# A change to a kernel

A Trainium2 kernel in raw Bass. Each change is traced through the code before it is run; then its result is given, and at the end why.

## The inputs

From the reference program:

~~~python
D_MODEL = 2048
BATCH = 1
SEQ = 256
DEPTH = 1
N_BRANCH = 4
BRANCH_W = 1024
POOL_W = BRANCH_W
POOL_WINDOWS = (2, 4, 8, 16)
POOL_GROUPS = len(POOL_WINDOWS)
POOL_GW = POOL_W // POOL_GROUPS
SGU_W = BRANCH_W
SGU_HEADS = 8
SGU_HD = SGU_W // SGU_HEADS
CHUNK = 128
N_Q_HEADS = 16
N_KV_HEADS = 2
Q_PER_KV = N_Q_HEADS // N_KV_HEADS
HEAD_DIM = 64
ATTN_W = N_Q_HEADS * HEAD_DIM
KV_W = N_KV_HEADS * HEAD_DIM
WINDOW = 128
BLOCK = 128
NUM_BUCKETS = 32
MAX_DISTANCE = 128
CONV_W = BRANCH_W
CONV_K = 31
ALPHA = (2 * DEPTH) ** 0.25
BETA = (8 * DEPTH) ** -0.25
LN_EPS = 1e-5
IN_SPLITS = (POOL_W, POOL_W,
             SGU_W, SGU_W, SGU_W,
             ATTN_W, KV_W, KV_W, ATTN_W,
             2 * CONV_W, CONV_W,
             N_BRANCH * D_MODEL)
D_IN = sum(IN_SPLITS)
SPLIT_POINTS = [int(p) for p in np.cumsum(IN_SPLITS)[:-1]]
MEM_LEN = 256
EPS = 1e-6
NEG = -1e30
BIG = 1e30
NSA_HEADS = 8
NSA_KV_HEADS = 2
NSA_GROUP = NSA_HEADS // NSA_KV_HEADS
NSA_DK = 128
def setup_inputs(seed=0):
    out = dict(first_inputs(seed))
    for name, value in second_inputs(seed + 1).items():
        if name != "x":
            out[name + "_2"] = value
    return out
def setup_inputs(seed=0):
    import zlib
    import numpy as np
    out = dict(_drawn_inputs(seed))
    spreads = {}
    factors = {'pool_scale': 5.426,
     'sgu_ln_g': 8.0,
     'sgu_ln_b': 8.0,
     'sgu_b': 4.556,
     'attn_sinks': 8.0,
     'rel_bias': 4.983,
     'conv_b': 8.0,
     'conv_ln_g': 6.306,
     'conv_ln_b': 6.868,
     'g_q_2': 3.012,
     'g_kc_2': 7.906,
     'g_ks_2': 5.666,
     'g_kw_2': 5.455,
     'b_gk_2': 3.682,
     'g_gla_out_2': 3.175,
     'g_cross_2': 8.0,
     'g_mem_2': 8.0,
     'g_cq_2': 8.0,
     'g_ck_2': 8.0,
     'g_ffn_2': 8.0}
    for name, (base, spread) in spreads.items():
        noise = np.random.default_rng([zlib.crc32(name.encode()), seed]).standard_normal(out[name].shape)
        drawn = base * np.exp(spread * noise) if base else spread * noise
        out[name] = jnp.asarray(drawn.astype(out[name].dtype))
    for name, factor in factors.items():
        out[name] = (out[name] * factor).astype(out[name].dtype)
    return out
~~~

## The kernel

This version passes the check below. Parts that the changes do not touch are left out, as marked.

~~~python
import math
from contextlib import ExitStack
import concourse.bass as bass
import numpy as np
from concourse import mybir
F32 = mybir.dt.float32
F32R = mybir.dt.float32r
ALU = mybir.AluOpType
ACT = mybir.ActivationFunctionType
AX = mybir.AxisListType.X
P = 128
NT = 2
D = 2048
KB = 1024
NR = 5
NH = 4
ALPHA = 2.0 ** 0.25
LN_EPS = 1e-5
RMS_EPS = 1e-6
BRANCH = 1024
NEG = -1e30
COLS = [range(0, 4), range(4, 9), range(9, 16)]
SLOPES = [2.0 ** -(h + 1) for h in range(8)]
def offsets(sizes):
    at, out = 0, {}
    for name, n in sizes:
        out[name] = (at, at + n)
        at += n
    return out, at
PP, PP_N = offsets([("conv_w", 248), ("conv_b", 8), ("sgu_b", 8), ("g_mix", 16), ("g_mem", 16), ("g_cross", 16),
# ... lines 31 to 33 left out
CC, CC_N = offsets([("ident", 128), ("upper", 256), ("sel", 144), ("diag", 128), ("anyvis", 2), ("cmp", 240),
# ... lines 35 to 45 left out
    def __init__(self, sem):
        self.sem, self.value, self.when = sem, 0, {}
def due(tok):
    if tok is None:
        return 0.0
    if isinstance(tok, list):
        return max([due(x) for x in tok] + [0.0])
    return tok[0].when.get(tok[1], 0.0)
class Lane:
    def __init__(self, engine, sem, cost):
        self.engine, self.count, self.waited = engine, Count(sem), {}
        self.now, self.cost = 0.0, cost
    def wait(self, *tokens):
        for tok in tokens:
            if tok is None:
                continue
            if isinstance(tok, list):
                self.wait(*tok)
                continue
            count, value = tok
            self.now = max(self.now, due(tok) + 0.1)
            if self.waited.get(count, 0) < value:
                self.waited[count] = value
                self.engine.wait_ge(count.sem, value)
    def do(self, fn, *tokens, cost=None):
        self.wait(*tokens)
        self.count.value += 1
        self.now += cost or self.cost
        self.count.when[self.count.value] = self.now
        fn(self.engine).then_inc(self.count.sem, 1)
        return (self.count, self.count.value)
    def then(self, fn, *tokens):
        return self.do(fn, self.last(), *tokens)
    def silent(self, fn, cost=None):
        self.now += cost or self.cost
        fn(self.engine)
    def last(self):
        return (self.count, self.count.value)
    def dma(self, out, in_, count, *tokens):
        self.wait(*tokens)
        count.value += 16
        self.engine.dma_start(out, in_).then_inc(count.sem, 16)
        return (count, count.value)
def build(nc, dr, out):
    ctx = ExitStack()
    with ctx:
        body(nc, dr, out, ctx)
def body(nc, dr, out, ctx):
    def sem(name):
        return ctx.enter_context(nc.semaphore(name))
# ... lines 96 to 99 left out
    def region(name, kib):
        where[name] = cursor[0]
        cursor[0] += int(kib * KB)
# ... lines 103 to 126 left out
    def at(reg, shape, dt=F32, off=0, name=None):
        names[0] += 1
        return nc.alloc_sbuf_tensor_at(name or f"t{names[0]}_{reg}", [P] + list(shape), dt, offset=where[reg] + int(off))
# ... lines 130 to 133 left out
    cc = at("cc", [CC_N])
    def par(name, a=0, b=None):
        lo, hi = PP[name]
        return pp[:, lo + a:(hi if b is None else lo + b)]
    def con(name, a=0, b=None):
        lo, hi = CC[name]
        return cc[:, lo + a:(hi if b is None else lo + b)]
    ident = con("ident")
    banks = [ctx.enter_context(nc.psum_tensor(f"ps{i}", [P, 512], F32)) for i in range(8)]
    V = Lane(nc.vector, sem("s_dve"), 0.3)
    S = Lane(nc.scalar, sem("s_act"), 0.4)
    T = Lane(nc.tensor, sem("s_pe"), 0.25)
    SP = Lane(nc.sync, sem("s_sp"), 0.0)
    def ready(*toks):
        while max([due(x) for x in toks]) > T.now - 0.6:
            yield
    raw_landed = [Count(sem(f"s_raw{i}")) for i in range(NR)]
    n_loads = [0]
    def load(dst, src, *tokens):
        n_loads[0] += 1
        return SP.dma(dst, src, Count(sem(f"s_load{n_loads[0]}")), *tokens)
    bg_free = {b: None for b in (4, 5, 6, 7)}
    flags = {}
    last_use = {}
    st = at("st", [128])
    class Chain:
        def __init__(self, pool, ring):
            self.pool, self.turn, self.tok = pool, 0, None
            self.lo, self.n, self.at = ring[0], ring[1], 0
        def start(self):
            self.tok = [V.last(), S.last(), T.last()]
        def bank(self):
            b = self.pool[self.turn % len(self.pool)]
            self.turn += 1
            T.wait(bg_free[b])
            return b
        def freed(self):
            return bg_free[self.pool[self.turn % len(self.pool)]]
        def stat(self, n):
            if self.at + n > self.n:
                self.at = 0
            a = self.lo + self.at
            self.at += n
            return st[:, a:a + n]
        def v(self, *fns, after=None, n=None):
            V.wait(self.tok, after)
            for fn in fns:
                tok = V.do(fn, cost=None if n is None else 0.07 + n / 960)
            self.tok = tok
            return tok
        def s(self, *fns, after=None, n=None):
            S.wait(self.tok, after)
            for fn in fns:
                tok = S.do(fn, cost=None if n is None else 0.2 + n / 1400)
            self.tok = tok
            return tok
        def pe(self, fns, after=None):
            T.wait(self.tok, after)
            for fn in fns[:-1]:
                T.silent(fn)
            self.tok = T.do(fns[-1])
            return self.tok
    class Operand:
        def __init__(self, reg, kts, off=0):
            self.hi = at(reg, [kts, 256], F32R, off)
            self.lo = at(reg, [kts, 256], F32R, off + kts * 1024)
            self.ready = [None] * kts
    def split_into(op, kt, n, src, tok, scale=1.0, scales=None, behind=None):
        if scales is None:
            a = S.do(lambda e: e.activation(op.hi[:, kt:kt + n, :], src, ACT.Copy, scale=scale), tok, behind)
            b = V.do(lambda e: e.scalar_tensor_tensor(out=op.lo[:, kt:kt + n, :], in0=src, scalar=scale,
                                                      in1=op.hi[:, kt:kt + n, :].bitcast(F32), op0=ALU.mult,
                                                      op1=ALU.subtract), a, behind)
        else:
            for k in range(n):
                sc = scales(kt + k)
                a = S.do(lambda e, k=k, sc=sc: e.activation(op.hi[:, kt + k, :], src[:, k, :], ACT.Copy, scale=sc),
                         tok, behind)
            for k in range(n):
                sc = scales(kt + k)
                b = V.do(lambda e, k=k, sc=sc: e.scalar_tensor_tensor(
                    out=op.lo[:, kt + k, :], in0=src[:, k, :], scalar=sc, in1=op.hi[:, kt + k, :].bitcast(F32),
                    op0=ALU.mult, op1=ALU.subtract), a, behind)
        for k in range(n):
            op.ready[kt + k] = b
        return b
    def turn_start(c, kt, src, tok):
        b = c.bank()
        ps = banks[b][:].rearrange("p (k n) -> p k n", k=2)
        T.wait(tok)
        for k in range(2):
            for t in range(NT):
                fn = lambda e, k=k, t=t: e.transpose(ps[:, k, t * P:(t + 1) * P], src(t, kt + k), ident)
                if k == 1 and t == 1:
                    got = T.do(fn)
                else:
                    T.silent(fn)
        return b, ps, got
    def turn_seq(c, op, kts, src, tok, scale=1.0, scales=None, behind=None):
        def finish():
            k0, b, ps, got = pend.pop()
            c.tok = bg_free[b] = split_into(op, k0, 2, ps, got, scale, scales, behind)
        pend = []
        for kt in kts:
            if len(c.pool) == 1 and pend:
                finish()
            yield from ready(tok, *[bg_free[b] for b in c.pool if len(c.pool) == 1])
            pend.insert(0, (kt,) + turn_start(c, kt, src, tok))
            if len(pend) > 1:
                finish()
# ... lines 244 to 246 left out
    def unit(name, w, n, kts, op, use, rows=None, need=(), k0=0):
        u = dict(name=name, w=w, n=n, kts=kts, op=op, use=use, rows=rows, index=len(units),
                 need=need, k0=k0)
        per = w.shape[2]
        assert kts % per == 0 and per * n <= 1024, (name, kts, per, n)
        for c in range(kts // per):
            chunks.append((u, c, per))
        units.append(u)
    raw_free = {}
    sent = [0]
# ... lines 257 to 259 left out
    def pump(most=10 ** 6):
        while sent[0] < min(most, len(chunks)) and (sent[0] < NR or sent[0] - NR in raw_free):
            d = sent[0]
            u, c, per = chunks[d]
            n = per * u["n"]
            tok = SP.dma(raw[:, d % NR, 0:n], u["w"][c].rearrange("p k n -> p (k n)"), raw_landed[d % NR],
                         raw_free.get(d - NR))
            ch_split[d] = ("raw", tok)
            sent[0] += 1
# ... lines 269 to 287 left out
    def pe_chunk(d):
# ... lines 289 to 316 left out
        for t in range(NT):
# ... lines 318 to 320 left out
            for k in range(per):
                kt = c * per + k
                for j, (x, w) in enumerate(((op.hi, h), (op.lo, h), (op.hi, l))):
# ... lines 324 to 326 left out
                    if k == per - 1 and j == 2:
                        toks.append(T.do(fn, cost=n / 2400.0))
                    else:
                        T.silent(fn, n / 2400.0)
# ... lines 331 to 335 left out
    def inverse_rms(c, x, scratch, r, r3, width, after=None):
        n = int(np.prod(x.shape[1:]))
        c.v(lambda e: e.tensor_tensor(scratch, x, x, ALU.mult), after=after, n=n)
        c.v(lambda e: e.tensor_reduce(r3, scratch, AX, ALU.add), n=n)
        c.v(lambda e: e.tensor_scalar(r, r, 1.0 / width, RMS_EPS, ALU.mult, ALU.add), n=8)
        c.s(lambda e: e.activation(r, r, ACT.Sqrt), n=1800)
        return c.v(lambda e: e.reciprocal(r, r), n=8)
    def norm(c, x, scratch, after=None, extra=None):
        rows, lead, width = x.shape[0], list(x.shape[1:-1]), x.shape[-1]
        n = int(np.prod(lead))
        r = c.stat(n)[0:rows, :]
        r3 = r if len(lead) == 1 else r.rearrange("p (a b) -> p a b", a=lead[0])
        inverse_rms(c, x, scratch, r, r3, width, after)
        c.v(lambda e: e.tensor_tensor(x, x, r3.unsqueeze(len(lead) + 1).to_broadcast([rows] + lead + [width]),
                                      ALU.mult), n=n * width)
        return c.tok
    def root(c, r, eps):
        c.v(lambda e: e.tensor_scalar(r, r, eps, None, ALU.add), n=8)
        c.s(lambda e: e.activation(r, r, ACT.Sqrt), n=1800)
        return c.v(lambda e: e.reciprocal(r, r), n=8)
    def turn_start_in_place(c, buf, col, tok):
        b = c.bank()
        T.wait(tok)
        for k in range(2):
            for t in range(NT):
                fn = lambda e, k=k, t=t: e.transpose(banks[b][:, k * 256 + t * P:k * 256 + (t + 1) * P],
                                                     buf[:, t, col + k * P:col + (k + 1) * P], ident)
                got = T.do(fn) if (k and t) else T.silent(fn)
        return b, got
    def turn_in_place(c, jobs):
        def finish():
            (buf, col, tok, scale, *other), b, got = pend.pop()
            dst = other[0] if other else buf[:, :, col:col + 256]
            src = banks[b][:].rearrange("p (k n) -> p k n", k=2)
            if scale is None:
                fn = lambda e: e.activation(dst, src, ACT.Copy)
            else:
                fn = lambda e: e.activation(dst, src, ACT.Copy, scale=scale)
            c.tok = bg_free[b] = S.do(fn, got)
        pend = []
# ... lines 376 to 383 left out
        finish()
    def attend(c, nh, nk, scores, bias, L, PT, values, emit, factor=None, sinks=None, gate=(),
               rows=None):
        yield from ready(c.tok, c.freed())
        b = c.bank()
        c.pe([lambda e, h=h: e.matmul(banks[b][:, h * nk:(h + 1) * nk], scores(h)[0], scores(h)[1], start=True,
                                      stop=True) for h in range(nh)])
        yield
        L3 = L[:, 0:nh * nk].rearrange("p (h k) -> p h k", h=nh)
        src = banks[b][:, 0:nh * nk].rearrange("p (h k) -> p h k", h=nh)
        if bias is not None:
            bg_free[b] = c.v(*bias(src, L3))
            src = L3
        mx, nm, sm = c.stat(nh), c.stat(nh), c.stat(nh)
        c.v(lambda e: e.tensor_reduce(mx, src, AX, ALU.max), n=nh * nk)
        if sinks is not None:
            ex = c.stat(nh)
# ... lines 401 to 406 left out
        else:
            c.v(lambda e: e.tensor_scalar(nm, mx, -1.0, None, ALU.mult), n=8)
        fns = [lambda e, h=h: e.activation(L3[:, h, :], src[:, h, :], ACT.Exp, bias=nm[:, h:h + 1],
                                           scale=rows[0][:, h:h + 1] if rows else 1.0,
                                           accum_out=sm[:, h:h + 1]) for h in range(nh)]
        if sinks is not None:
            fns.append(lambda e: e.activation(ex, ex, ACT.Exp))
        a = c.s(*fns)
        if bias is None:
# ... lines 416 to 418 left out
        b = c.bank()
        tiles = [(h, k) for h in range(nh) for k in range(nk // P)]
        got = c.pe([lambda e, m=m, h=h, k=k: e.transpose(banks[b][:, m * P:(m + 1) * P],
                                                         L3[:, h, k * P:(k + 1) * P], ident)
# ... lines 423 to 435 left out
        w = values(0, 0).shape[-1]
        nkt = nk // P
        c.pe([lambda e, h=h, k=k: e.matmul(banks[b][:, h * w:(h + 1) * w], PT[:, (h * nkt + k) * P:(h * nkt + k + 1) * P],
                                           values(h, k), start=(k == 0), stop=(k == nkt - 1)) for h, k in tiles])
# ... lines 440 to 444 left out
    rel = at("R0", [16])
    oh = at("R0", [384], off=64)
    gt = at("R0", [384], off=2048)
    kd = at("H4", [NT, 2, 2, 64])
    kT = at("H4", [2, 256], off=2048)
# ... lines 450 to 453 left out
    LP1 = at("H3", [4, 512])
    B1 = at("M0", [16, 256])
    glu = at("H5", [NT, 1024])
    acc = at("Y1a", [8, 256])
# ... lines 458 to 466 left out
    py = at("H0", [NT, 1024])
# ... lines 468 to 470 left out
    G = at("W", [NT, 512])
    yc, yd = Operand("Y0a", 8), Operand("Y1a", 8)
    yb, ya = Operand("Y0a", 8), Operand("Y1a", 8)
    X = at("H0", [NT, D])
    mop = Operand("A", 16)
    def in1(name, use, need=()):
        lo, hi = S1[name]
        unit(name, dr["w_in"][name], hi - lo, 16, xop, use, need=need)
    def keep(dst, name, free=None):
        def use(t, ps, tok):
            d = dst(t)
            last_use[name] = S.do(lambda e: e.activation(d, ps[:, 0:d.shape[-1]], ACT.Copy), tok,
                                  last_use[free] if free else last_use["x_split"])
            return last_use[name]
        return use
    def keep_silu(dst, name, free=None):
        def use(t, ps, tok):
            d = dst(t)
            a = S.do(lambda e: e.activation(d, ps[:], ACT.Tanh, scale=0.5), tok,
                     last_use[free] if free else last_use["x_split"])
            last_use[name] = V.do(lambda e: e.scalar_tensor_tensor(out=d, in0=d, scalar=1.0, in1=ps[:], op0=ALU.add,
                                                                   op1=ALU.mult), a)
            return last_use[name]
        return use
    def halves_of(buf):
        return [lambda t, i=i: buf[:, t, i * 512:(i + 1) * 512] for i in range(2)]
# ... lines 497 to 501 left out
    def use_dg(i):
        def use(t, ps, tok):
            d = glu[:, t, i * 512:(i + 1) * 512]
            last_use[f"dg{i}{t}"] = S.do(lambda e: e.activation(d, ps[:], ACT.Tanh, scale=0.5), tok)
            return last_use[f"dg{i}{t}"]
        return use
    def use_dv(i):
        def use(t, ps, tok):
            d = glu[:, t, i * 512:(i + 1) * 512]
            r = V.do(lambda e: e.scalar_tensor_tensor(out=d, in0=d, scalar=1.0, in1=ps[:], op0=ALU.add,
                                                      op1=ALU.mult), tok, last_use[f"dg{i}{t}"])
            last_use[f"dv{i}"] = r
            return r
        return use
# ... lines 516 to 520 left out
            def use_g(t, ps, tok):
                last_use[f"G{t}"] = S.do(lambda e: e.activation(G[:, t, :], ps[:], ACT.Tanh, scale=0.5), tok,
                                         last_use.get(f"G{t}"))
                return last_use[f"G{t}"]
            def use_b(t, ps, tok, n=n):
                m = merged[:, t, n * 512:(n + 1) * 512]
                d = m if first else G[:, t, :]
                r = V.do(lambda e: e.scalar_tensor_tensor(out=d, in0=G[:, t, :], scalar=1.0, in1=ps[:], op0=ALU.add,
                                                          op1=ALU.mult), tok, last_use[f"G{t}"])
                last_use[f"G{t}"] = r
                if not first:
                    last_use[f"G{t}"] = V.do(lambda e: e.tensor_tensor(m, m, G[:, t, :], ALU.add), r,
                                             last_use[f"m{n}"])
                last_use[f"m{n}"] = last_use[f"G{t}"]
                return r
            in1(f"g{i}{n}", use_g)
            unit(f"b{i}{n}", dr["w_branch"][f"{i}{n}"], 512, 8, op, use_b)
    for i, d in enumerate(halves_of(dd)):
        in1(f"dd{i}", keep_silu(d, f"dd{i}"))
    branch_units(2, yc, True)
    for i, d in enumerate(halves_of(sv)):
        in1(f"v{i}", keep(d, f"v{i}", "attn"))
    for i, d in enumerate(halves_of(su)):
        in1(f"u{i}", keep(d, f"u{i}", "attn"))
    for i, d in enumerate(halves_of(sg)):
        in1(f"bg{i}", keep_silu(d, f"bg{i}", "attn"))
    branch_units(3, yd, False)
    for i, d in enumerate(halves_of(pa)):
        in1(f"a{i}", keep(d, f"a{i}", "conv"))
    for i, d in enumerate(halves_of(pg)):
        in1(f"ag{i}", keep_silu(d, f"ag{i}", "conv"))
    branch_units(1, yb, False)
    branch_units(0, ya, False)
    def use_out(n):
        def use(t, ps, tok):
            d = X[:, t, n * 512:(n + 1) * 512]
            r = V.do(lambda e: e.scalar_tensor_tensor(out=d, in0=d, scalar=ALPHA, in1=ps[:], op0=ALU.mult,
                                                      op1=ALU.add), tok, last_use["x"])
            last_use["wo"] = r
            return r
        return use
    for n in range(4):
        unit(f"wo{n}", dr["w_out"][n], 512, 16, mop, use_out(n))
    C1, C2, C3 = Chain([4], (0, 48)), Chain([5], (48, 48)), Chain([6, 7], (96, 32))
    def until(*names_):
        while not all(flags.get(x) for x in names_):
            yield
    def bias_table():
        a = V.do(lambda e: e.memset(rel[32:33, :], NEG))
        T.wait(bg_free[6])
        got = T.do(lambda e: e.matmul(banks[6][0:16, 0:384], rel[0:33, :], oh[0:33, :], start=True, stop=True),
                   a, t_rel, t_oh)
        yield
        c = V.do(lambda e: e.tensor_copy(gt[0:16, :], banks[6][0:16, 0:384]), got)
        bg_free[6] = c
        w = load(dr["toep"], gt[0:16, :].unsqueeze(1).to_broadcast([16, P, 384]), c)
        last_use["table"] = w
        yield 5
        src = bass.AP(dr["toep"].tensor, 127, [[383, P], [384 * P, 16], [1, 256]])
        last_use["B1"] = load(B1[:], src, w)
        flags["B1"] = True
    def attention_start():
        c = C1
        yield from until("kv")
        c.v(*[lambda e, t=t, r=r: e.tensor_copy(kd[:, t, :, r, :], kv[:, t, 0:128].rearrange("p (g d) -> p g d", g=2))
              for t in range(NT) for r in range(2)], after=last_use["kv"])
        yield
        yield from ready(c.tok, c.freed())
        b = c.bank()
        c.pe([lambda e, g=g, t=t: e.transpose(banks[b][:, g * 256 + t * P:g * 256 + (t + 1) * P],
                                              kd[:, t, g, :, :].rearrange("p r d -> p (r d)"), ident)
              for g in range(2) for t in range(NT)])
        yield
        bg_free[b] = c.s(lambda e: e.activation(kT[:].rearrange("p g n -> p (g n)"), banks[b][:], ACT.Copy))
        yield from until("q0")
        c.pool = [4, 5]
        yield from turn_in_place(c, [(q1s, 256 * i, last_use["q0"], None, qT[:, 2 * i:2 * i + 2, :])
                                     for i in range(2)])
        yield from until("q1")
        yield from turn_in_place(c, [(q1s, 256 * i, last_use["q1"], None, qT[:, 2 * i:2 * i + 2, :])
                                     for i in range(2, 4)])
        c.pool = [4]
        last_use["attn_start"] = c.tok
        flags["attn_start"] = True
    def attention_part(c, parity):
        yield from until("attn_start", "B1")
        c.tok = last_use["attn_start"]
        L, PT = LP1[:, 2 * parity, :], LP1[:, 2 * parity + 1, :]
        p0 = 64 * parity
        for t in range(NT):
            nk = P * (t + 1)
            nh = 512 // nk
            for g0 in [8 * g + parity + 2 * i for g in range(2) for i in range(0, 4, nh)]:
                heads = slice(g0, g0 + 2 * nh - 1, 2)
                g = g0 // 8
                def bias(ps, L3):
                    V.wait(last_use["B1"])
                    return [lambda e: e.scalar_tensor_tensor(out=L3, in0=ps, scalar=0.125,
                                                             in1=B1[:, heads, 256 - nk:256], op0=ALU.mult,
                                                             op1=ALU.add)]
                def emit(i, ps, inv):
                    V.wait(last_use["cg1"])
                    h = g0 + 2 * i
                    o, z = q1s[:, t, h * 64:h * 64 + 64], cg[:, t, h * 64:h * 64 + 64]
                    return lambda e: e.scalar_tensor_tensor(out=o, in0=ps, scalar=inv, in1=z, op0=ALU.mult,
                                                            op1=ALU.mult)
                yield from attend(
                    c, nh, nk,
                    lambda i: (qT[p0:p0 + 64, (g0 + 2 * i) // 2, t * P:(t + 1) * P], kT[p0:p0 + 64, g, 0:nk]),
                    bias, L, PT, lambda i, k: kv[:, k, 128 + g * 64:192 + g * 64], emit,
                    sinks=par("sinks")[:, heads], gate=("cg0", "cg1"))
        last_use[f"attn{parity}"] = c.tok
        flags[f"attn{parity}"] = True
    def attention_end():
        yield from until("attn0", "attn1")
        c = C1
        c.pool = [4, 5]
        a = [last_use["attn0"], last_use["attn1"]]
        yield from turn_seq(c, yc, range(0, 8, 2), lambda t, k: q1s[:, t, k * P:(k + 1) * P], a, scale=0.5)
        last_use["attn"] = [V.last(), T.last(), S.last()]
        flags["attn"] = True
    def layer_norm_rows(c, x, t_rows):
        mv = c.stat(4).rearrange("p (t b) -> p t b", t=2)
        for t in range(NT):
            s6 = c.stat(12)
            c.v(*[lambda e, i=i: e.bn_stats(s6[:, 6 * i:6 * i + 6], x[:, t, i * 512:(i + 1) * 512])
                  for i in range(2)])
            c.v(lambda e: e.bn_aggr(mv[:, t, :], s6))
        yield
        root(c, mv[:, :, 1], LN_EPS)
        yield
        for i in range(2):
            xx = x[:, :, i * 512:(i + 1) * 512]
            def row(j):
                return rows2[:, j, i * 512:(i + 1) * 512].unsqueeze(1).to_broadcast([P, NT, 512])
            c.v(*[lambda e, t=t: e.tensor_scalar(xx[:, t, :], xx[:, t, :], mv[:, t, 0:1], mv[:, t, 1:2],
                                                 ALU.subtract, ALU.mult) for t in range(NT)])
            yield
            c.v(lambda e: e.tensor_tensor(xx, xx, row(0), ALU.mult), after=t_rows, n=1024)
            yield
            c.v(lambda e: e.tensor_tensor(xx, xx, row(1), ALU.add), n=1024)
            yield
    def conv():
        c = C3
        yield from until("dv0", "dv1", "B1")
        t_rows = load(rows2[:], dr["conv_ln"], last_use["table"])
        yield from turn_in_place(c, [(glu, 256 * i, last_use["dv1"], None) for i in range(4)])
        gT = c.tok
        for q in range(0, 8, 4):
            c.tok = gT
            for j in range(30, -1, -1):
                sh = 30 - j
                fns = []
                for kt in range(q, q + 4):
# ... lines 675 to 677 left out
                    if j == 30:
                        fns.append(lambda e, x=x, y=y, w=w: e.tensor_scalar(y, x, w, None, ALU.mult))
                    else:
                        fns.append(lambda e, x=x, y=y, w=w: e.scalar_tensor_tensor(out=y, in0=x, scalar=w, in1=y,
                                                                                   op0=ALU.mult, op1=ALU.add))
                c.v(*fns)
# ... lines 684 to 716 left out
    def sgu():
        c = C1
        yield from until("v0", "v1", "conv_rows", "attn")
        t_rows = load(rows2[:], dr["sgu_ln"], last_use["conv_rows"])
        t_w = load(wsT[:], dr["sgu_wT"], last_use["attn"])
        c.tok = last_use["v1"]
        yield from layer_norm_rows(c, sv, t_rows)
        last_use["sgu_rows"] = c.tok
        m = c.v(lambda e: e.tensor_tensor(wsT[:], wsT[:], con("upper", 0, 128).unsqueeze(1).to_broadcast(
            [P, 8, P]), ALU.mult), after=[t_w, t_cc])
        yield from until("u0", "u1", "bg0", "bg1")
# ... lines 728 to 749 left out
    def pool():
        c = C2
        yield from until("conv", "sgu")
        t_pm = load(pm[:], dr["pool_mat"], last_use["sgu_rows"])
        t_pw = load(pw[:], dr["pool_w"], last_use["sgu"])
        yield from until("a0", "a1", "ag0", "ag1")
        c.pool = [4, 5, 6, 7]
# ... lines 757 to 759 left out
        for i in range(0, 8, 2):
# ... lines 761 to 763 left out
            for k in range(2):
                ct, o = i + k, k * 256
                fns.append(lambda e, o=o, ct=ct: e.matmul(
                    banks[b][:, o:o + 256], pa[:, 0, ct * P:(ct + 1) * P], pm[:, 0, ct // 2, :], start=True,
                    stop=False, skip_group_check=True))
                fns.append(lambda e, o=o, ct=ct: e.matmul(
                    banks[b][:, o + P:o + 256], pa[:, 1, ct * P:(ct + 1) * P], pm[:, 1, ct // 2, P:256],
                    start=False, stop=True, skip_group_check=True))
# ... lines 772 to 796 left out
    def finish_one():
        c = C2
        yield from until("pool")
        last_use["x"] = load(X[:], dr["x"], last_use["pool"])
        yield from until("g03")
        free = T.last()
        for n in range(4):
            yield from until(f"b0{n}")
            yield from turn_seq(c, mop, [4 * n, 4 * n + 2], lambda t, k: merged[:, t, k * P:(k + 1) * P],
                                last_use[f"m{n}"], scale=0.5, behind=[free])
        flags["merged"] = True
# ... lines 808 to 818 left out
    CM, CL = Chain([6, 7], (0, 64)), Chain([4, 5, 6, 7], (64, 64))
    CG, CK, CA, CB = (Chain([4 + i], (32 * i, 32)) for i in range(4))
    def x_stats(c, n, after=None):
        c.v(*[lambda e, t=t: e.bn_stats(xst[:, t, n, :], X[:, t, n * 512:(n + 1) * 512]) for t in range(NT)],
            after=after)
    def x_mean_var(c):
        mv = c.stat(4).rearrange("p (t b) -> p t b", t=2)
        c.v(*[lambda e, t=t: e.bn_aggr(mv[:, t, :], xst[:, t, :, :].rearrange("p a b -> p (a b)"))
              for t in range(NT)])
        return mv
    def x_rms(c, col):
        mv = x_mean_var(c)
        r = keepers[:, col:col + 2]
        c.v(lambda e: e.tensor_tensor(r, mv[:, :, 0], mv[:, :, 0], ALU.mult))
        c.v(lambda e: e.tensor_tensor(r, r, mv[:, :, 1], ALU.add))
        return root(c, r, RMS_EPS)
    def mem_stats():
        c = CM
        yield from until("pool")
        yield 24
        t_k = load(mem_tok[:], dr["mem"], last_use["pool"])
        yield from until("merged")
        c.start()
        t_m = load(memT32[:], dr["memT"], c.tok)
        yield 3
        for k in range(0, 16, 2):
# ... lines 845 to 860 left out
        def use_mem(t, ps, tok, i=i):
            return S.do(lambda e: e.activation(ckv[i][:, t, :], ps[:], ACT.Copy, scale=keepers[:, t:t + 1]),
                        tok, last_use["rmem"])
        unit(nm_, dr["w_" + nm_], 512, 16, memop, use_mem, need=("mem",))
    def ln_one():
# ... lines 866 to 868 left out
        c.start()
        t_r = load(lnrow2[:], dr["ln"], c.tok)
        for n in range(4):
            yield from until(f"wo{n}")
# ... lines 873 to 877 left out
        for n in range(4):
            x = X[:, :, n * 512:(n + 1) * 512]
            def row(i):
                return lnrow2[:, i, n * 512:(n + 1) * 512].unsqueeze(1).to_broadcast([P, NT, 512])
            c.tok = stat_tok
            c.v(*[lambda e, t=t: e.tensor_scalar(x[:, t, :], x[:, t, :], mv[:, t, 0:1], mv[:, t, 1:2], ALU.subtract,
# ... lines 884 to 902 left out
    def rscale(t):
        return keepers[:, 2 + t:3 + t]
    def keep2(dst, name):
        def use(t, ps, tok):
            d = dst(t)
            n = d.shape[-1]
            r = S.do(lambda e: e.activation(d, ps[:, 0:n], ACT.Copy, scale=rscale(t)), tok, last_use["rx"],
                     last_use["free2"])
            last_use[name] = r
            return r
        return use
    def in2(name, n, use):
        unit("2" + name, dr["w_in2"][name], n, 16, hop, use, need=("x1",))
# ... lines 916 to 919 left out
    def use_hid(which):
        def use(t, ps, tok):
            a = S.do(lambda e: e.activation(hid[0:30, :], ps[0:30, 0:256], ACT.Tanh, scale=0.5), tok,
                     last_use["free2"], last_use.get("hk"))
            r = V.do(lambda e: e.scalar_tensor_tensor(out=hid[0:30, :], in0=hid[0:30, :], scalar=1.0,
                                                      in1=ps[0:30, 0:256], op0=ALU.add, op1=ALU.mult), a)
            last_use["hid" + which] = r
            flags["hid" + which] = True
            return r
        return use
    def use_rl(i):
        def use(t, ps, tok):
            d = rl[:, t, i * 512:(i + 1) * 512]
            a = S.do(lambda e: e.activation(d, ps[:], ACT.Tanh, scale=half_r[:, t:t + 1]), tok, last_use["rx"],
                     last_use["free2"])
            r = V.do(lambda e: e.scalar_tensor_tensor(out=d, in0=d, scalar=1.0, in1=ps[:], op0=ALU.add,
                                                      op1=ALU.mult), a)
            last_use[f"rl{i}"] = r
            return r
        return use
# ... lines 940 to 972 left out
    def pair(buf, h, col=0):
        return buf[:, h % 2, col + (h // 2) * 256:col + (h // 2) * 256 + 256]
    def gla():
        c = CG
        yield from until("2ga")
        c.start()
        t_w = load(glw[0:16, :], dr["w_gk2"], c.tok)
        t_b = load(glb[:], dr["b_gk"], c.tok)
        c.pool = [4, 5]
        g = gw[:, :, 0:24]
        c.v(lambda e: e.tensor_tensor(g, g, par("b_gate").unsqueeze(1).to_broadcast([P, NT, 24]), ALU.add))
        c.s(lambda e: e.activation(g, g, ACT.Tanh, scale=0.5))
        c.v(lambda e: e.tensor_scalar(g, g, 1.0, 0.5, ALU.add, ALU.mult),
# ... lines 986 to 1042 left out
        def finish_head(h):
            c.tok = [out_tok[h], norm_tok[0]]
            norm_tok[0] = norm(c, vl[:, :, h * 256:(h + 1) * 256], gsq[:])
# ... lines 1046 to 1104 left out
        def some():
            if ahead:
                kept = c.tok
                ahead.pop(0)()
                c.tok = kept
        def plan(h, behind):
            ahead.append(lambda: prelude(h, behind))
            for j in range(len(COLS)):
                ahead.append(lambda j=j: weigh(h, j))
# ... lines 1114 to 1205 left out
    LP = at("Y1a", [4, 512])
# ... lines 1207 to 1210 left out
    def compress_operand(c, col, pe, after=None):
        fns = []
        for l1 in range(2):
            for h in range(2):
                s = kcvc[:, h, col:col + 256].rearrange("p (w l) -> p l w", l=16)[:, :, l1:l1 + 15]
                d = kp[:, 16 * l1:16 * l1 + 16, 15 * h:15 * h + 15]
                fns.append(lambda e, s=s, d=d, l1=l1: e.tensor_tensor(
                    d, s, pe[:, 16 * l1:16 * l1 + 16].unsqueeze(2).to_broadcast([P, 16, 15]), ALU.add))
        return c.v(*fns, after=after)
    def small_out(c, which, t_w2):
# ... lines 1221 to 1250 left out
    def compress():
# ... lines 1252 to 1254 left out
        c.start()
        t_w2 = load(w2[:], dr["w_c2"], c.tok)
        yield from turn_in_place(c, [(kcvc, 0, last_use["kcvc"], None), (kcvc, 256, last_use["kcvc"], None)])
        flags["kp_k"] = compress_operand(c, 0, par("pe_k"))
# ... lines 1259 to 1276 left out
        c.v(lambda e: e.tensor_reduce(mx, L3, AX, ALU.max))
        c.v(lambda e: e.tensor_tensor(L3, L3, mx.unsqueeze(2).to_broadcast([P, 16, 15]), ALU.subtract))
        c.s(lambda e: e.activation(Lc[:], Lc[:], ACT.Exp))
        yield
        c.v(lambda e: e.tensor_reduce(sm, L3, AX, ALU.add))
        c.v(lambda e: e.reciprocal(sm, sm))
        c.v(lambda e: e.tensor_tensor(sm3, sm3, gw[:, :, 0:24:3], ALU.mult), after=last_use["gates"])
        c.v(lambda e: e.tensor_tensor(sm3, sm3, con("anyvis").unsqueeze(2).to_broadcast([P, 2, 8]), ALU.mult))
        c.v(lambda e: e.tensor_tensor(L3, L3, sm.unsqueeze(2).to_broadcast([P, 16, 15]), ALU.mult))
        yield from until("hidv")
        yield from small_out(c, "v", t_w2)
# ... lines 1288 to 1315 left out
    def nsa_prep():
        c = CA
        yield from until("2q0", "2q1")
        c.pool = [6]
        c.start()
        c.v(lambda e: e.tensor_scalar(par("g_q"), par("g_q"), P ** -0.5, None, ALU.mult))
        a = norm(c, nq[:].rearrange("p t (h d) -> p (t h) d", d=P), LP3[:])
        yield
        yield from turn_in_place(c, [(nq, 256 * i, a, par("g_q")) for i in range(4)])
        yield from keys_ready(c, "ksvs", ksvs, "g_ks")
        last_use["nsa_ready"] = c.tok
        flags["nsa_ready"] = True
    def keys_ready(c, nm, buf, gain):
        yield from until("2" + nm)
        x4 = buf[:, :, 0:256].rearrange("p t (h d) -> p t h d", d=P)
        a = norm(c, x4, LP3[:, 0:4, :].rearrange("p (t h) d -> p t h d", t=2), after=last_use[nm])
        yield
        yield from turn_in_place(c, [(buf, 0, a, par(gain))])
        flags[nm + "T"] = True
    def nsa_part(c, base):
# ... lines 1336 to 1339 left out
        L, PT = LP[:, base // 2, :], LP[:, base // 2 + 1, :]
        for part, buf in enumerate((ksvs, kwvw)):
# ... lines 1342 to 1347 left out
            for t, g0, nh in ((0, base, 4), (1, base, 2), (1, base + 2, 2)):
                nk = P * (t + 1)
                def bias(ps, L3):
                    return [lambda e, i=i: e.scalar_tensor_tensor(
                        out=L3[:, i, :], in0=con("dist", 256 - nk, 256), scalar=SLOPES[g0 + i], in1=ps[:, i, :],
                        op0=ALU.mult, op1=ALU.add) for i in range(nh)]
                def emit(i, ps, inv):
                    o = o_nsa[:, t, (g0 + i) * P:(g0 + i + 1) * P]
                    if part == 0:
                        return lambda e: e.tensor_scalar(o, ps, inv, None, ALU.mult)
                    return lambda e: e.scalar_tensor_tensor(out=o, in0=ps, scalar=inv, in1=o, op0=ALU.mult,
                                                            op1=ALU.add)
                yield from attend(
                    c, nh, nk, lambda i: (pair(nq, g0 + i)[:, t * P:(t + 1) * P], buf[:, (g0 + i) // 4, 0:nk]),
                    bias, L, PT, lambda i, k: buf[:, k, 256 + (g0 + i) // 4 * P:384 + (g0 + i) // 4 * P], emit,
                    factor=gw[:, t, 3 * g0 + 1 + part:3 * (g0 + nh - 1) + 2 + part:3])
        last_use[f"nsa{base}"] = c.tok
        flags[f"nsa{base}"] = True
    def use_add(n):
        def use(t, ps, tok):
            d = X[:, t, n * 512:(n + 1) * 512]
            last_use["add"] = V.then(lambda e: e.tensor_tensor(d, d, ps[:], ALU.add), tok)
            return last_use["add"]
        return use
# ... lines 1372 to 1376 left out
    LX = at("Y0a", [8, 512])
# ... lines 1378 to 1382 left out
    def cross_in():
        c = CG
        yield from until("wp0", "gla")
        c.start()
        c.pool = [4, 5]
        free = c.tok
        for n in range(4):
            yield from until(f"wp{n}")
            yield from turn_seq(c, cop, [4 * n, 4 * n + 2], lambda t, k: X[:, t, k * P:(k + 1) * P],
                                last_use["add"], scales=lambda k: par("g_cross", k, k + 1), behind=free)
        flags["cross_in"] = True
    def cross_norm():
        c = CK
        yield from until("wp0")
        c.start()
        for n in range(4):
            yield from until(f"wp{n}")
            x_stats(c, n, after=last_use["add"])
        last_use["rx2"] = x_rms(c, 4)
        flags["x2"] = True
    def use_cq(t, ps, tok):
        last_use["cq"] = S.do(lambda e: e.activation(cqs[:, t, :], ps[:], ACT.Copy, scale=keepers[:, 4 + t:5 + t]), tok,
                              last_use["rx2"])
        return last_use["cq"]
    unit("cq", dr["w_cq"], 512, 16, cop, use_cq, need=("x2",))
    def cross_q():
        c = CG
        yield from until("cq", "cross_in")
        c.start()
        yield from turn_in_place(c, [(cqs, 0, last_use["cq"], par("g_cq"), cqT[:, :, 0:256]),
                                     (cqs, 256, last_use["cq"], par("g_cq"), cqT[:, :, 256:512])])
        flags["cqT"] = True
    def cross_rms():
        c = CK
        yield from until("cq")
        c.start()
        r = cqr[:]
        last_use["cqr"] = inverse_rms(c, cqs[:].rearrange("p t (h d) -> p (t h) d", d=P), csq[:], r, r, P)
        flags["cqr"] = True
# ... lines 1422 to 1427 left out
        def emit(h, ps, inv):
            o = co[:, t, (g0 + h) * P:(g0 + h + 1) * P]
            return lambda e: e.tensor_scalar(o, ps, inv, None, ALU.mult)
# ... lines 1431 to 1434 left out
    def cross_out():
        c = CG
        yield from until("cross0", "cross1", "cross2", "cross3")
        c.pool = [4, 5, 6, 7]
        c.start()
        yield from turn_seq(c, coop, [0, 2], lambda t, k: co[:, t, k * P:(k + 1) * P], c.tok)
# ... lines 1441 to 1443 left out
    Z = Operand.__new__(Operand)
# ... lines 1445 to 1461 left out
    def ffn_norm():
        c = CK
        yield from until("wc0")
        c.start()
        for n in range(4):
            yield from until(f"wc{n}")
            x_stats(c, n, after=last_use["add"])
        x_rms(c, 6)
        r = keepers[:, 6:8]
        c.v(lambda e: e.tensor_scalar(half[:, 0:2], r, 0.5, None, ALU.mult))
        last_use["half"] = c.v(lambda e: e.tensor_tensor(half[:, 2:4], r, half[:, 0:2], ALU.mult))
        flags["x3"] = True
    def use_gate(n):
        def use(t, ps, tok):
            a = S.do(lambda e: e.activation(G[:, t, :], ps[:], ACT.Tanh, scale=half[:, t:t + 1]), tok,
                     last_use["half"], last_use[f"z{n - 1}"] if n else [V.last(), T.last()])
            return V.do(lambda e: e.scalar_tensor_tensor(out=G[:, t, :], in0=G[:, t, :], scalar=1.0, in1=ps[:],
                                                         op0=ALU.add, op1=ALU.mult), a)
        return use
    def use_up(n):
        def use(t, ps, tok):
            r = V.then(lambda e: e.scalar_tensor_tensor(out=G[:, t, :], in0=ps[:], scalar=half[:, 2 + t:3 + t],
                                                        in1=G[:, t, :], op0=ALU.mult, op1=ALU.mult), tok)
            last_use[f"up{n}"] = r
            return r
        return use
# ... lines 1488 to 1491 left out
    def use_final(n):
        def use(t, ps, tok):
            d = X[:, t, n * 512:(n + 1) * 512]
            r = V.then(lambda e: e.tensor_tensor(d, d, ps[:], ALU.add), tok)
            SP.dma(out[t * P:(t + 1) * P, n * 512:(n + 1) * 512], d, outs, r)
            return r
        return use
# ... lines 1499 to 1505 left out
    def step(forced=False):
        if forced:
            T.now += 0.3
        for th in list(threads):
            if th[1] > 0 and not forced:
                th[1] -= 1
                continue
            try:
                th[1] = (next(th[0]) or 1) - 1
            except StopIteration:
                threads.remove(th)
    t_x = []
    for g in range(4):
        t_x.append(load(X32[:, 4 * g:4 * g + 4, :], dr["xT"][:, 4 * g:4 * g + 4, :]))
        pump(g + 1)
    pump()
    t_cc = load(cc[:], dr["cc"])
    t_rel = load(rel[0:32, :], dr["rel_bias"])
    t_oh = load(oh[0:33, :], dr["onehot"])
    t_pp = load(pp[:], dr["pp"])
    V.do(lambda e: e.memset(st[:], 0.0))
    for d in range(max(NH, 4)):
# ... lines 1528 to 1535 left out
        def ok():
            if (c + 1) * per == u["kts"] and not all(flags.get(x) for x in u["need"]):
                return False
            if u["rows"] is not None:
                return flags.get("kp_" + u["name"][1]) is not None
            return all(u["op"].ready[u["k0"] + k] is not None for k in range(c * per, (c + 1) * per))
# ... lines 1542 to 1551 left out
            V.wait(t_pp, t_cc)
            T.wait(t_cc)
        if u["name"] == "ck1" and (c + 1) * per == u["kts"]:
            flags["kp_kdone"] = T.last()
        while nxt < len(chunks) and nxt <= d + NH and (chunks[nxt][0]["rows"] is not None or
                                                       hl["n"] - NH < 0 or (hl["n"] - NH) in hl["pe"]):
            if nxt not in ch_split:
                break
            split_chunk(nxt)
            nxt += 1
        step()
    SP.wait((outs, outs.value))
def _constants():
    i = np.arange(P)
    cc = np.zeros((P, CC_N), np.float32)
    def put(name, a):
        cc[:, CC[name][0]:CC[name][1]] = a
    put("ident", np.eye(P))
    up = np.ones((P, 256))
    up[:, :P] = i[None, :] >= i[:, None]
    put("upper", up)
    put("sel", np.broadcast_to((np.arange(144) % 16 == 0)[None, :], (P, 144)))
    put("diag", (i[None, :] >= i[:, None]) & (i[None, :] // 16 == i[:, None] // 16))
    t = np.stack([i, i + P], 1)
    put("anyvis", t >= 31)
    w = np.arange(15)
    cmp_ = np.zeros((P, 2, 8, 15), np.float32)
    for tt in range(2):
        tok = i[:, None] + P * tt
        for h in range(8):
            cmp_[:, tt, h, :] = np.where(tok >= w * 16 + 31, -SLOPES[h] * (tok - (w * 16 + 15.5)), NEG)
    put("cmp", cmp_.reshape(P, 240))
    d = i[:, None] + P - np.arange(256)[None, :]
    put("dist", np.where(d >= 0, -d.astype(np.float64), -1e34))
    oh = np.zeros((33, 384), np.float32)
    for m in range(384):
        dd = 255 - m
        if 0 <= dd < 128:
            if dd < 16:
                b = dd
            else:
                b = min(31, 16 + int(math.log(dd / 16) / math.log(8.0) * 16))
            oh[b, m] = 1
        else:
            oh[32, m] = 1
    pm = np.zeros((4, 256, 256), np.float32)
    for g, win in enumerate((2, 4, 8, 16)):
        for t_ in range(256):
            lo = max(t_ + 1 - win, 0)
            pm[g, lo:t_ + 1, t_] = np.float32(1.0) / np.float32(min(t_ + 1, win))
            pm[g, t_, t_] -= 1
    pm = pm.reshape(4, 2, P, 256).transpose(2, 1, 0, 3).copy()
    return cc, oh, pm
def kernel(**inputs):
    import concourse.bacc as _bacc
    from concourse.bass_utils import run_bass_kernel_spmd as _run
    x = {k: np.asarray(v) for k, v in inputs.items()}
    nc = _bacc.Bacc("TRN2", target_bir_lowering=False, num_devices=1)
    arrays, dr = {}, {}
    def give(name, a):
        a = np.ascontiguousarray(a)
        arrays[name] = a
        return nc.dram_tensor(name, a.shape, mybir.dt.from_np(a.dtype), kind="ExternalInput").ap()
    def pack(name, blocks, per):
        flat, spans, off = [], [], 0
        for b in blocks:
            K, n = b.shape
            flat.append(b.reshape(K // P // per, per, P, n).transpose(0, 2, 1, 3).reshape(-1))
            spans.append((off, K // P // per, n))
            off += K * n
        ap = give(name, np.concatenate(flat))
        return [ap[o:o + c * P * per * n].rearrange("(c p k n) -> c p k n", p=P, k=per, n=n) for o, c, n in spans]
    def cols(w, width=512):
        return [w[:, a:a + width] for a in range(0, w.shape[1], width)]
    w = x["w_in"][0]
    dr["w_in"] = {}
    wide = [k for k in S1 if k != "kv"]
    for k, ap in zip(wide, pack("w_in", [w[:, S1[k][0]:S1[k][1]] for k in wide], 2)):
        dr["w_in"][k] = ap
    dr["w_in"]["kv"] = pack("w_kv", [w[:, S1["kv"][0]:S1["kv"][1]]], 4)[0]
    wb = x["w_branch"][0]
    keys = [(i, n) for i in range(4) for n in range(4)]
    dr["w_branch"] = {f"{i}{n}": ap for (i, n), ap in zip(keys, pack("w_branch", [
        wb[i][:, n * 512:(n + 1) * 512] for i, n in keys], 2))}
    dr["w_out"] = pack("w_out", cols(x["w_out"][0]), 2)
    w = x["w_in_2"][0]
    dr["w_in2"] = dict(zip(S2, pack("w_in2", [w[:, a:b] for a, b in S2.values()], 2)))
    dr["w_in2"]["ga"] = pack("w_ga", [np.concatenate([w[:, 2560:2584], w[:, 4632:4648]], 1)], 16)[0]
    dr["w_ck1"] = pack("w_ck1", [x["w_ck1_2"][0]], 4)[0]
    dr["w_cv1"] = pack("w_cv1", [x["w_cv1_2"][0]], 4)[0]
    w = x["w_out_2"][0]
    dr["w_out2"] = pack("w_out2", cols(np.concatenate([w[BRANCH:], w[:BRANCH]])), 2)
    dr["w_cq"] = pack("w_cq", [x["w_cq_2"][0]], 2)[0]
    dr["w_ck"] = pack("w_ck", [x["w_ck_2"][0]], 2)[0]
    dr["w_cv"] = pack("w_cv", [x["w_cv_2"][0]], 2)[0]
    dr["w_co"] = pack("w_co", cols(x["w_co_2"][0]), 2)
    dr["w_gu"] = pack("w_gu", cols(x["w_gu_2"][0]), 2)
    dr["w_down"] = pack("w_down", cols(x["w_down_2"][0]), 2)
    def chan(v):
        return v.reshape(-1, P).T
    def rows(v, n=P):
        return np.broadcast_to(v[None], (n,) + v.shape)
    pp = {
        "conv_w": x["conv_w"][0].T.reshape(8, P, 31).transpose(1, 0, 2).reshape(P, 248),
        "conv_b": chan(x["conv_b"][0]), "sgu_b": x["sgu_b"][0].T, "g_mix": chan(x["g_mix_2"][0]),
        "g_mem": chan(x["g_mem_2"][0]), "g_cross": chan(x["g_cross_2"][0]), "g_ffn": chan(x["g_ffn_2"][0]),
        "pool_scale": chan(x["pool_scale"][0]), "g_q": chan(x["g_q_2"][0]), "g_kc": chan(x["g_kc_2"][0]),
        "g_ks": chan(x["g_ks_2"][0]), "g_kw": chan(x["g_kw_2"][0]), "g_cq": chan(x["g_cq_2"][0]),
        "g_ck": chan(x["g_ck_2"][0]), "g_nsa": chan(x["g_nsa_out_2"][0]), "g_gla": chan(x["g_gla_out_2"][0]),
        "pe_k": x["pe_k_2"][0].T, "pe_v": x["pe_v_2"][0].T, "sinks": rows(x["attn_sinks"][0]),
        "b_gate": rows(x["b_nsa_gate_2"][0]),
    }
    dr["pp"] = give("pp", np.concatenate([pp[k] for k in PP], 1))
    cc, oh, pm = _constants()
    dr["cc"] = give("cc", cc)
    dr["onehot"] = give("onehot", oh)
    dr["pool_mat"] = give("pool_mat", pm)
    dr["rel_bias"] = give("rel_bias", x["rel_bias"])
    dr["xT"] = give("xT", x["x"][0].T.reshape(16, P, 256).transpose(1, 0, 2))
    dr["memT"] = give("memT", x["mem_2"][0].T.reshape(16, P, 256).transpose(1, 0, 2))
    dr["x"] = give("x", x["x"][0].reshape(NT, P, D).transpose(1, 0, 2))
    dr["mem"] = give("mem", x["mem_2"][0].reshape(NT, P, D).transpose(1, 0, 2))
    dr["conv_ln"] = give("conv_ln", rows(np.stack([x["conv_ln_g"][0], x["conv_ln_b"][0]])))
    dr["sgu_ln"] = give("sgu_ln", rows(np.stack([x["sgu_ln_g"][0], x["sgu_ln_b"][0]])))
    dr["ln"] = give("ln", rows(np.stack([x["ln_g"][0], x["ln_b"][0]])))
    dr["sgu_wT"] = give("sgu_wT", x["sgu_w"][0].transpose(2, 0, 1))
    dr["pool_w"] = give("pool_w", x["pool_w"][0].reshape(8, P, 256).transpose(1, 0, 2))
    dr["w_gk2"] = give("w_gk2", x["w_gk2_2"][0])
    dr["b_gk"] = give("b_gk", rows(x["b_gk_2"][0]))
    dr["w_c2"] = give("w_c2", np.stack([x["w_ck2_2"][0], x["w_cv2_2"][0]]).reshape(2, 2, P, P).transpose(2, 0, 1, 3))
    dr["toep"] = nc.dram_tensor("toep", [16, P, 384], F32).ap()
    out = nc.dram_tensor("out", [256, D], F32, kind="ExternalOutput").ap()
    build(nc, dr, out)
    r = _run(nc, [arrays], core_ids=[0])
    return r.results[0]["out"].reshape(1, 256, D)
~~~

## The check

Each version is built for the chip and then run in the instruction-level simulator with its race detector on. The run must end, and the outputs must be finite and agree with the reference within bounds. A version can fail by a data race, a semaphore race, a deadlock, NaN or inf, wrong values, a read of memory that it has not written, or a refusal by the build. The simulator fills memory that was never written with NaN and refuses most reads of bytes that still belong to an earlier tile.

## Change 1, to the kernel above

~~~diff
--- before.py
+++ after.py
@@ -573,11 +573,15 @@
         yield
         c = V.do(lambda e: e.tensor_copy(gt[0:16, :], banks[6][0:16, 0:384]), got)
         bg_free[6] = c
-        w = load(dr["toep"], gt[0:16, :].unsqueeze(1).to_broadcast([16, P, 384]), c)
+        w = load(dr["toep"], gt[0:16, :], c)
         last_use["table"] = w
-        yield 5
-        src = bass.AP(dr["toep"].tensor, 127, [[383, P], [384 * P, 16], [1, 256]])
-        last_use["B1"] = load(B1[:], src, w)
+        yield 2
+        quarters = []
+        for h in range(0, 16, 4):
+            src = bass.AP(dr["toep"].tensor, 127 + 384 * h, [[-1, P], [384, 4], [1, 256]])
+            quarters.append(load(B1[:, h:h + 4, :], src, w))
+            yield
+        last_use["B1"] = quarters
         flags["B1"] = True
     def attention_start():
         c = C1
@@ -1679,7 +1683,7 @@
     dr["w_gk2"] = give("w_gk2", x["w_gk2_2"][0])
     dr["b_gk"] = give("b_gk", rows(x["b_gk_2"][0]))
     dr["w_c2"] = give("w_c2", np.stack([x["w_ck2_2"][0], x["w_cv2_2"][0]]).reshape(2, 2, P, P).transpose(2, 0, 1, 3))
-    dr["toep"] = nc.dram_tensor("toep", [16, P, 384], F32).ap()
+    dr["toep"] = nc.dram_tensor("toep", [16, 384], F32).ap()
     out = nc.dram_tensor("out", [256, D], F32, kind="ExternalOutput").ap()
     build(nc, dr, out)
     r = _run(nc, [arrays], core_ids=[0])
~~~

### Trace

1. Hunks in diff order.
   - Hunk 1, write side: `load(dr["toep"], gt[0:16, :], c)` drops the 128-fold broadcast. It touches `gt` (region R0) and the DRAM scratch `toep`.
   - Hunk 1, read side: `yield 5` becomes `yield 2`, and one load of `B1` becomes four loads of `B1[:, h:h + 4, :]` with a yield after each. It touches `B1` (M0, 16 x 256 fp32) and three more load semaphores.
   - Hunk 1, token: `last_use["B1"]` becomes a list of four tokens, and the flag is set after the last yield.
   - Hunk 2: `toep` shrinks from `[16, P, 384]` to `[16, 384]`.

2. Write side, shapes. `gt = at("R0", [384], off=2048)` is a [128, 384] tensor, so `gt[0:16, :]` is [16, 384]. The destination `dr["toep"]` is now [16, 384]. Both are F32, so no cast is asked of a DMA issued from SP. The source starts on partition 0 and steps partitions only in dim 0. The write waits on `c`, the VectorE copy that fills `gt[0:16, :]` from bank 6. All 384 columns are copied, so no unwritten byte is sent. Element [h, m] lands at flat address 384h + m.

3. Does the new read fetch the same numbers? The old address was 127 + 383p + 49152h + j. Row (h, p) of the old scratch starts at 49152h + 384p, so the column inside it was 127 - p + j, and every such row held `gt[h]`. The old value is `gt[h, 127 - p + j]`.
   The new address is 127 + 384·h0 - p + 384·hh + j, with h0 in 0, 4, 8, 12 and hh in 0..3. That is row h0 + hh, column 127 - p + j.
   - First: h=0, p=0, j=0 gives column 127 in both.
   - Middle: h=6, p=64, j=100 gives h0=4, hh=2 and address 127 + 1536 - 64 + 768 + 100 = 2467 = 384·6 + 163. The old column is 127 - 64 + 100 = 163.
   - Last: h=15, p=127, j=255 gives 127 + 4608 - 127 + 1152 + 255 = 6015 = 384·15 + 255. The old column is 255.
   The two formulas agree for every element.

4. Does any address leave the scratch? The smallest is p=127, h=0, j=0: 0. The largest is p=0, h=15, j=255: 5760 + 382 = 6142, and the tensor holds 6144 elements. Columns span 0 to 382, so no access spills into another head's row. Bounds hold on both ends.

5. Is a partition step of -1 legal in this operand? The -1 is on the DRAM side, paired with SBUF partitions, whose own pattern `B1[:, h:h + 4, :]` steps forward. The rule that a partition must come from dim 0 concerns the SBUF side, and dim 0 there is P. The Trainium skill does not say whether a DMA's DRAM pattern may step backwards; it reports backward steps only for engine operands. The innermost dim stays `[1, 256]`, so each descriptor is a forward run of 1024 bytes. This leaves a residual doubt about a builder check, with no printed line that refuses it.

6. Overlapping source rows: partition p and p+1 read 255 shared elements. The Trainium skill's DMA page forbids a repeated element in a destination and allows it in a source. The destinations name each element once: quarter h0 covers heads h0..h0+3, and 0..3, 4..7, 8..11, 12..15 tile all 16 heads of `B1` without overlap. Shapes match: [128, 4, 256] on both sides. Descriptors are 512 per quarter over 16 engines, about 32 each, far below 65,535.

7. Is the DRAM write-then-read ordered? Each quarter calls `load(..., src, w)`. In the first, `SP.wait(w)` emits `wait_ge(s_loadN, 16)`. In the next three, `self.waited.get(count, 0) < value` is 16 < 16, false, so no instruction is emitted, yet the earlier wait already stands ahead of them on the same SP queue. The write has its own `Count`, whose full 16 means the data landed. The shorter `yield 2` only makes SP block longer; it removes no semaphore.

8. Can SP blocking there close a cycle? The wait for `w` needs only that DMA, which was issued after its own wait on `c`. `c` needs the bank 6 matmul, and that wait existed already at the write load. Weight loads queued behind are delayed, but `w` needs none of them beyond what was issued before. No cycle forms.

9. Do readers wait for all four quarters? `bias` calls `V.wait(last_use["B1"])`. In `Lane.wait` a list goes through `self.wait(*tok)`, so four separate waits are emitted, each at 16 on its own semaphore. `due` also has a list branch. `attention_part` enters only after `until("attn_start", "B1")`, and the flag is set after the list is stored, so the key exists. The slices `B1[:, heads, 256 - nk:256]` may span quarters, and all are waited for.

10. Does moving the first load earlier expose an older tenant of M0? The old load followed four skipped steps, the new first one follows one. SP could have gathered other waits through `pump` in between. The region layout lines and `merged` declaration are left out, so no older tenant can be read off. The explicit dependence was only `w` before as now, and `w` itself follows `c` on VectorE. Nothing printed names an earlier M0 user. Later writes to `merged` come after attention output passes through VectorE and PE, after V has waited for every quarter.

11. R0 reuse: `conv` loads `rows2` after `last_use["table"]`, still `w`, so `gt` has been read out by then. The quarters read `toep`, not R0, so they add no hazard with `rows2`.

12. Schedule shift: the old resume came on the fifth step and set the flag. The new one loads on steps 2, 3, 4, 5 and sets the flag on step 6. `conv` and both attention parts start one step later. Bank use stays guarded by `bg_free`; bank 6 was released with `bg_free[6] = c`. A plain `yield` gives `(None or 1) - 1 = 0`, which is valid in `step`.

13. Semaphores: the printed loads number about two dozen, each with its own, plus five raw and four lane semaphores. Three more stay well below 256. Parts of the kernel are left out, but nothing suggests hundreds.

14. Weighing. Values agree element by element, bounds hold at 0 and 6142, and every reader waits for all four loads. The riskiest new access is the backward DRAM read in `[[-1, P], [384, 4], [1, 256]]`: its order is closed by the wait on `w` and its range by step 4, while acceptance of the sign by the builder is unproven. A lesser risk is the earlier issue into M0. The forecast is that the version passes; if not, a build refusal of the negative step comes first.

Verdict before the run: it passes the check (chance of passing: 77 in 100).

### Result

The version was refused by the build.

~~~text
ValueError: I-550: neuron-cc cannot compile the DMA traced at kernel.py:87. Its source access pattern on toep is [[-1, 128], [384, 4], [1, 256]] ([step, count] in elements, after Bass reshaped it to match the other side), starting at element 127. Dim 0 has a step of -1, and only a later dim may step backwards through DRAM. Issue one DMA for each step of dim 0, or copy in forward order and reorder afterwards (a matmul with a flipped identity reverses the partitions of finite values).
  line 1689, in kernel: r = _run(nc, [arrays], core_ids=[0])
~~~

## Trying a fix

Step 5 raised this doubt: I-550 refuses the -1 over 128 partitions in [[-1, 128], [384, 4], [1, 256]], starting at element 127. Dim 0 must not step backwards. With 32 copies per row, a step of 383 serves 32 partitions, so four partition quarters suffice and the scratch stays smaller.

~~~diff
--- before.py
+++ after.py
@@ -574,11 +574,11 @@
         c = V.do(lambda e: e.tensor_copy(gt[0:16, :], banks[6][0:16, 0:384]), got)
         bg_free[6] = c
-        w = load(dr["toep"], gt[0:16, :], c)
+        w = load(dr["toep"], gt[0:16, :].unsqueeze(1).to_broadcast([16, 32, 384]), c)
         last_use["table"] = w
         yield 2
         quarters = []
-        for h in range(0, 16, 4):
-            src = bass.AP(dr["toep"].tensor, 127 + 384 * h, [[-1, P], [384, 4], [1, 256]])
-            quarters.append(load(B1[:, h:h + 4, :], src, w))
+        for p0 in range(0, P, 32):
+            src = bass.AP(dr["toep"].tensor, 127 - p0, [[383, 32], [384 * 32, 16], [1, 256]])
+            quarters.append(load(B1[p0:p0 + 32, :, :], src, w))
             yield
         last_use["B1"] = quarters
@@ -1684,5 +1684,5 @@
     dr["b_gk"] = give("b_gk", rows(x["b_gk_2"][0]))
     dr["w_c2"] = give("w_c2", np.stack([x["w_ck2_2"][0], x["w_cv2_2"][0]]).reshape(2, 2, P, P).transpose(2, 0, 1, 3))
-    dr["toep"] = nc.dram_tensor("toep", [16, 384], F32).ap()
+    dr["toep"] = nc.dram_tensor("toep", [16, 32, 384], F32).ap()
     out = nc.dram_tensor("out", [256, D], F32, kind="ExternalOutput").ap()
     build(nc, dr, out)
~~~

Copy b of head h now gives column 127 - p0 - b + j, the old value for partition p0 + b. Addresses run from 31 to 196575 of 196608, and all steps are forward. The four destinations cover all 128 partitions, and readers wait for all four tokens. What remains is the earlier issue into M0, where no older tenant is printed; a race there could have been hidden by the refusal. Passing is the likelier outcome. Chance of passing: 80 in 100.

The patched version passed the check.

The run confirms that the build accepts the 32-copy scratch and the step of 383, and that values and order hold; it was not made on a chip. The patch cures the fault. It gives up the 16 x 384 scratch for 16 x 32 x 384 and splits `B1` by partitions instead of heads. The M0 risk named in the forecast did not show. `yield 2` was not tested alone. No other hand-built DRAM pattern is printed.

## Why change 1 failed

The deciding rule comes from the build's message: a DMA's DRAM pattern may step backwards only in a later dim, and this change put its backward step in the dim that is matched with the partitions of `B1`. The earlier kernel stayed clear of it by storing 128 copies of each row, so that `[383, P]` moved one row on and one column back with a positive step.

On a chip. The build refuses this version, so no program exists and nothing reaches a chip.

The trace in hindsight. Step 5 met the right pattern and left it open. It asked "Is a partition step of -1 legal in this operand?", found that the SBUF side steps forward, and ended with a residual doubt and "no printed line that refuses it". The verdict was a pass all the same, although step 14 ranked a build refusal of this step first among the risks. The printed code gave a warning: the old scratch spent 128 copies per head to turn the column 127 - p into a positive step, which is pointless if `[-1, P]` can be built.

Step 10's order for `merged` is borne out by printed lines: `branch_units(2, yc, True)` writes it first, from a `yc` that `attention_end` fills after both attention parts. Which buffers share M0 stays unseen, as that step says, and the patched version, which keeps `yield 2`, passed the race detector. The address arithmetic of steps 3 and 4 holds on recount, and so does the order on `w` in step 7, on which the patched version still rests.

Step 12 says too much with "start one step later". Only the flag `B1` is certain to come one step later: `conv` also waits for `dv0` and `dv1`, and `attention_part` for `attn_start`, so they start later only where `B1` is the last flag to be set.

To carry over. When a change gives a DMA's DRAM pattern a negative step, look at which dim carries it once Bass has reshaped the pattern to match the other side: the build refuses a backward step in dim 0, while its message allows one in a later dim. A removed copy or skewed row pitch, such as 128 rows read at step 383, may have existed to keep that step positive.
